# A change to a kernel

A Trainium2 kernel in Tile. Each change is traced through the code before it is run; then its result is given, and at the end why.

## The inputs

From the reference program:

~~~python
D_MODEL = 1024
BATCH = 1
SEQ = 1024
DEPTH = 2
GRID_W = 64
CTX_LEN = 256
N_MIXERS = 2
EPS = 1e-6
S5_GC = 16
S5_G = D_MODEL // S5_GC
S5_P = 64
MLA_H = 16
MLA_NOPE = 64
MLA_ROPE = 32
MLA_V = 64
MLA_QL = D_MODEL // 2
MLA_KVL = D_MODEL // 4
MLA_QK = MLA_NOPE + MLA_ROPE
ROPE_BASE = 10000.0
Q_BLOCK = 128
FFN_HIDDEN = ((8 * D_MODEL + 3 * 256 - 1) // (3 * 256)) * 256
kernel_name = 'hybrid_s5_mla_adaln_prefix_trunk'
_drawn_inputs = setup_inputs
def setup_inputs(seed: int = 0) -> dict:
    key = jax.random.key(seed)
    ks = iter(jax.random.split(key, 64))
    f32 = jnp.float32
    D = D_MODEL
    NA = (DEPTH + 1) // 2
    NB = DEPTH // 2
    def nrm(shape, scale):
        return jax.random.normal(next(ks), shape, f32) * scale
    n = jnp.arange(S5_P, dtype=f32)
    return {
        'x': nrm((BATCH, SEQ, D), 1.0),
        'c': nrm((BATCH, D), 1.0),
        'ctx': nrm((BATCH, CTX_LEN, D), 1.0),
        'c_ctx': nrm((D,), 1.0),
        'mod_w': nrm((DEPTH, D, 6 * D), 0.5 * D ** -0.5),
        'mod_b': nrm((DEPTH, 6 * D), 0.02),
        'norm_mix': 1.0 + nrm((DEPTH, D), 0.02),
        'norm_ffn': 1.0 + nrm((DEPTH, D), 0.02),
        'ffn_w_in': nrm((DEPTH, D, 2 * FFN_HIDDEN), D ** -0.5),
        'ffn_w_out': nrm((DEPTH, FFN_HIDDEN, D), FFN_HIDDEN ** -0.5),
        's5_w_in': nrm((NA, D, D), D ** -0.5),
        's5_A_re': -0.5 + nrm((NA, 2, S5_G, S5_P), 0.01),
        's5_A_im': math.pi * n + nrm((NA, 2, S5_G, S5_P), 0.01),
        's5_log_step': jax.random.uniform(next(ks), (NA, 2, S5_G), f32, math.log(1e-3), math.log(1e-1)),
        's5_B_re': nrm((NA, 2, S5_G, S5_P, S5_GC), (2 * S5_GC) ** -0.5),
        's5_B_im': nrm((NA, 2, S5_G, S5_P, S5_GC), (2 * S5_GC) ** -0.5),
        's5_C_re': nrm((NA, 2, S5_G, S5_GC, S5_P), S5_P ** -0.5),
        's5_C_im': nrm((NA, 2, S5_G, S5_GC, S5_P), S5_P ** -0.5),
        's5_D': nrm((NA, D), 1.0),
        's5_w_glu': nrm((NA, D, 2 * D), D ** -0.5),
        's5_w_out': nrm((NA, D, D), D ** -0.5),
        'mla_w_in': nrm((NB, D, MLA_QL + MLA_KVL + MLA_ROPE), D ** -0.5),
        'mla_q_a_norm': 1.0 + nrm((NB, MLA_QL), 0.02),
        'mla_kv_a_norm': 1.0 + nrm((NB, MLA_KVL), 0.02),
        'mla_w_q_b': nrm((NB, MLA_QL, MLA_H * MLA_QK), MLA_QL ** -0.5),
        'mla_w_kv_b': nrm((NB, MLA_KVL, MLA_H * (MLA_NOPE + MLA_V)), MLA_KVL ** -0.5),
        'mla_q_norm': 1.0 + nrm((NB, MLA_QK), 0.02),
        'mla_k_norm': 1.0 + nrm((NB, MLA_QK), 0.02),
        'mla_w_o': nrm((NB, MLA_H * MLA_V, D), (MLA_H * MLA_V) ** -0.5),
    }
def setup_inputs(seed=0):
    import zlib
    import numpy as np
    out = dict(_drawn_inputs(seed))
    spreads = {}
    factors = {'ctx': 7.948,
     'c_ctx': 3.31,
     'norm_mix': 8.0,
     'norm_ffn': 6.52,
     's5_A_re': 8.0,
     's5_A_im': 3.028,
     's5_log_step': 3.649,
     's5_B_re': 4.44,
     's5_B_im': 4.391,
     's5_C_re': 4.298,
     's5_C_im': 4.118,
     'mla_q_a_norm': 8.0,
     'mla_kv_a_norm': 8.0,
     'mla_w_q_b': 2.831,
     'mla_q_norm': 8.0,
     'mla_k_norm': 8.0}
    for name, (base, spread) in spreads.items():
        noise = np.random.default_rng([zlib.crc32(name.encode()), seed]).standard_normal(out[name].shape)
        drawn = base * np.exp(spread * noise) if base else spread * noise
        out[name] = __import__('jax').numpy.asarray(drawn.astype(out[name].dtype))
    for name, factor in factors.items():
        out[name] = (out[name] * factor).astype(out[name].dtype)
    return out
~~~

## The kernel

This version passes the check below. Parts that the changes do not touch are left out, as marked.

~~~python
import math
import numpy as np
import concourse.bass as bass
import concourse.tile as tile
from concourse import mybir
F32 = mybir.dt.float32
F32R = mybir.dt.float32r
I32 = mybir.dt.int32
AF = mybir.ActivationFunctionType
ALU = mybir.AluOpType
AX = mybir.AxisListType
PSUM = bass.MemoryType.PSUM
DRAM = bass.MemoryType.DRAM
D = 1024
SEQ = 1024
CTX = 256
TB = 8
JC = CTX // TB
JL = SEQ // TB
J = JC + JL
TOK = CTX + SEQ
HID = 2816
NH = HID // 128
G = 64
P = 64
C16 = 16
HEADS = 16
QK = 96
EPS = 1e-6
GRID_W = 64
ROPE = 32
ROPE_BASE = 10000.0
MAGIC = 12582912.0
TWO_PI_DOWN = 6.283185
# ... lines 35 to 38 left out
SCALE = QK ** -0.5
def _units(w):
    k, n = w.shape
    return np.ascontiguousarray(
        w.reshape(k // 128, 128, n // 128, 128).transpose(2, 1, 0, 3)).reshape(n // 128, 128, k)
def _swap_index():
    i = np.arange(ROPE).reshape(2, 2, ROPE // 4)
    return i[:, ::-1].reshape(-1)
def _rope_rows():
    half = ROPE // 2
    n = np.arange(SEQ)
    row = (n // GRID_W).astype(np.float32)
    col = (n % GRID_W).astype(np.float32)
    inv = np.float32(ROPE_BASE) ** (-np.arange(0, half, 2, dtype=np.float32) / np.float32(half))
    ang = np.stack([row[:, None] * inv, col[:, None] * inv], axis=1).astype(np.float32)
    cos, sin = np.cos(ang), np.sin(ang)
    c = np.stack([cos, cos], axis=2).reshape(SEQ, ROPE).T
    s = np.stack([-sin, sin], axis=2).reshape(SEQ, ROPE).T
    order = (8 * np.arange(JL)[None, :] + np.arange(TB)[:, None]).reshape(-1)
    return c[:, order].astype(np.float32), s[:, order].astype(np.float32)
def _constants():
    k = {}
    k["ident"] = np.eye(128, dtype=np.float32)
    idx = np.zeros((128, J), np.float32)
    j = np.arange(J)
    idx[:64] = j
    idx[64:] = np.where(j < JC, JC - 1 - j, J - 1 + JC - j)
    k["idx"] = idx
    dm = np.zeros((128, C16), np.float32)
    for p in range(128):
        if p % 32 < 16:
            dm[p, p % 32] = 1.0
    k["dmask"] = dm
    c, s = _rope_rows()
    one = np.ones((64, SEQ), np.float32)
    k["tq"] = np.stack([np.concatenate([one, c, s]), np.concatenate([c, s, one])], axis=1).reshape(128, 2 * SEQ)
    tk = np.concatenate([c, s, c, s])
    tc_ = np.concatenate([np.ones((ROPE, CTX)), np.zeros((ROPE, CTX))] * 2).astype(np.float32)
    k["tk"] = np.concatenate([tc_, tk], axis=1).astype(np.float32)
    r = np.arange(128)
    m = np.ones((128, 2 * 128), np.float32)
    m[:, 0:128] = ((r[:, None] < 64) & (r[:, None] % 32 == r[None, :] % 32))
    k["sel"] = m
    qs = np.zeros((128, 8), np.float32)
    qs[:96, 0] = 1.0
    qs[:32, 1] = 1.0
    qs[64:, 1] = 1.0
    qs[:64, 2] = 1.0
    qs[64:, 3] = 1.0
    qs[:32, 4] = 1.0
    k["rsel"] = qs
    return k
def _prepare(inp):
# ... lines 92 to 99 left out
    o["cT"] = cc.reshape(2, 8, 128).transpose(2, 1, 0).reshape(128, 16)
    mw = a["mod_w"]
    o["mw0"] = mw[0][:, :2048].reshape(8, 128, 4, 512).transpose(2, 1, 0, 3).reshape(4, 128, 4096)
    o["mt0"] = mw[0][:, 2048:].T.reshape(32, 128, D)
    o["mt1"] = mw[1].T.reshape(48, 128, D)
    o["modb"] = a["mod_b"].reshape(2, 48, 128).transpose(2, 0, 1).reshape(128, 96)
# ... lines 106 to 113 left out
    o["are"] = a["s5_A_re"][0].transpose(0, 2, 1).reshape(128, G)
    o["aim"] = a["s5_A_im"][0].transpose(0, 2, 1).reshape(128, G)
    o["ls"] = np.repeat(a["s5_log_step"][0][:, None, :], P, axis=1).reshape(128, G)
    o["bre"] = a["s5_B_re"][0].transpose(0, 2, 1, 3).reshape(128, G * C16)
    o["bim"] = a["s5_B_im"][0].transpose(0, 2, 1, 3).reshape(128, G * C16)
    o["cre"] = a["s5_C_re"][0].transpose(0, 3, 1, 2).reshape(128, G * C16)
    o["cim"] = a["s5_C_im"][0].transpose(0, 3, 1, 2).reshape(128, G * C16)
    dk = np.zeros((4, 32, 16), np.float32)
    dk[:, :16, :] = a["s5_D"][0].reshape(16, 4, 16).transpose(1, 2, 0)
    o["dk"] = dk.reshape(128, 16)
    w = a["mla_w_in"][0]
    sw = _swap_index()
# ... lines 126 to 149 left out
def trunk(tc, I, out, dbg=None):
    nc = tc.nc
    dbg = dbg or {}
    V, S, Q, T = nc.vector, nc.scalar, nc.gpsimd, nc.tensor
    dma = nc.sync.dma_start
    def mul(o, a, b, e=V):
        e.tensor_tensor(o, a, b, op=ALU.mult)
    def add(o, a, b, e=V):
        e.tensor_tensor(o, a, b, op=ALU.add)
    def sub(o, a, b, e=V):
        e.tensor_tensor(o, a, b, op=ALU.subtract)
    def ts(o, a, s1, s2, o0, o1, e=V):
        e.tensor_scalar(o, a, s1, s2, op0=o0, op1=o1)
    def copy(o, a):
        S.activation(o, a, AF.Copy)
    def split(h, l, x):
        S.activation(h, x, AF.Copy)
        V.tensor_tensor(l, x, h.bitcast(F32), op=ALU.subtract)
    opened = []
    def pool(name, bufs=1, side="left", space=None):
        kw = {} if space is None else {"space": space}
        cm = tc.tile_pool(name=name, bufs=bufs, side=side, reuse_waits="tile", **kw)
        p = cm.__enter__()
        opened.append((p, cm))
        return p
    def close(*ps):
        for p in ps:
            i = [k for k, (q, _) in enumerate(opened) if q is p][0]
            opened.pop(i)[1].__exit__(None, None, None)
    cp = pool("root")
    wp = pool("w", 3)
    dcm = tc.tile_pool(name="dr", bufs=1, space=DRAM)
    dp = dcm.__enter__()
    pp = None
    def psA():
        return pp.tile([128, 2, 512], F32, name="psA", tag="psA", bufs=2)
    def psB(n=4):
        return pp.tile([128, 512], F32, name="psB", tag="psB", bufs=n)
    def load_w(ap, n):
        raw = wp.tile([128, 1024], F32, name="wr", tag="wr")
        h = wp.tile([128, 1024], F32R, name="wh", tag="wh")
        l = wp.tile([128, 1024], F32R, name="wl", tag="wl")
        dma(raw[:, :n * 128], ap)
        split(h[:, :n * 128], l[:, :n * 128], raw[:, :n * 128])
        return h, l
    def mm3(outs, w, xs, nk):
        h, l = w
        for k in range(nk):
            wk = slice(k * 128, k * 128 + 128)
            for i, (ww, part) in enumerate(((l, 0), (h, 1), (h, 0))):
                for n, o in enumerate(outs):
                    T.matmul(o, ww[:, wk], xs(k, n)[part],
                             start=(k == 0 and i == 0), stop=(k == nk - 1 and i == 2))
    def const(name, w, p=cp):
        t = p.tile([128, w], F32, name=name)
        dma(t, I[name])
        return t
    ident = const("ident", 128)
    sel = const("sel", 256)
    ones = sel[:, 128:256]
    modb = const("modb", 96)
# ... lines 211 to 213 left out
    eps = cp.tile([128, 1], F32, name="eps")
    V.memset(eps, EPS)
    hpi = cp.tile([128, 1], F32, name="hpi")
    V.memset(hpi, math.pi / 2)
    magic = cp.tile([128, 1], F32, name="magic")
    V.memset(magic, MAGIC)
    modv = [cp.tile([128, 48, 2], F32, name=f"mod{l}") for l in range(2)]
    amul = cp.tile([128, 4, 8, 2], F32, name="amul")
    def mod_bias(l, i0, i1):
        add(modv[l][:, i0:i1, :], modv[l][:, i0:i1, :],
            modb[:, l * 48 + i0:l * 48 + i1, None].to_broadcast([128, i1 - i0, 2]))
    def mod_gain(l, half):
        i = (1 if half == 0 else 4) * 8
        n = 2 * l + half
        V.scalar_tensor_tensor(amul[:, n], modv[l][:, i:i + 8, :], 1.0,
                               gn[:, n * 8:n * 8 + 8, None].to_broadcast([128, 8, 2]),
                               op0=ALU.add, op1=ALU.mult)
    def mshift(l, half, ft, v):
        return modv[l][:, (0 if half == 0 else 24) + ft, v:v + 1]
    def mgate(l, half, ft, v):
        return modv[l][:, (16 if half == 0 else 40) + ft, v:v + 1]
    def rstd_of(p, sq_fns, dim, ncol, nsub, pst):
        acc = p.tile([128, ncol], F32, name="acc", tag="nacc", bufs=1)
        for i, f in enumerate(sq_fns):
            if i == 0:
                f(acc)
            else:
                sq = p.tile([128, ncol], F32, name="sq", tag="ns", bufs=3)
                f(sq)
                add(acc, acc, sq)
        pt = pst()
        w = ncol // nsub
        for n in range(nsub):
            T.matmul(pt[:, n, :w], ones, acc[:, n * w:n * w + w], start=True, stop=True)
        r = p.tile([128, ncol], F32, name="rst", tag="nr", bufs=1)
        S.activation(acc.rearrange("p (n w) -> p n w", n=nsub), pt[:, :nsub, :w], AF.Sqrt,
                     bias=eps, scale=1.0 / dim)
        V.reciprocal(r, acc)
        return r
    def modnorm(p, xs, ncol, nsub, ranges, l, half, outs, pst, shape=lambda t: t):
        def sqf(x):
            return lambda o: S.activation(shape(o), x, AF.Square)
        r = rstd_of(p, [sqf(x) for x in xs], D, ncol, nsub, pst)
        for ft in range(8):
            t = p.tile([128, ncol], F32, name="nt", tag="ns", bufs=3)
            mul(shape(t), xs[ft], shape(r))
            for view, v in ranges:
                ts(view(t), view(t), amul[:, 2 * l + half, ft, v:v + 1], mshift(l, half, ft, v),
                   ALU.mult, ALU.add)
            o = outs(ft)
            split(o[:, 0, :ncol], o[:, 1, :ncol], t)
    def mixed(t):
        return t.rearrange("p (t j) -> p t j", j=J)
    R0 = ((lambda t: mixed(t)[:, :, 0:JC], 1), (lambda t: mixed(t)[:, :, JC:J], 0))
    RL = ((lambda t: t, 0),)
    RC = ((lambda t: t, 1),)
    def hl_of(tiles, w):
        return lambda k, n: (tiles[k][:, 0, n * w:n * w + w], tiles[k][:, 1, n * w:n * w + w])
    ubd = [dp.tile([128, TOK], F32, name=f"ub{f}") for f in range(8)]
    ybd = [dp.tile([128, TOK], F32, name=f"yb{f}") for f in range(8)]
    ktd = [dp.tile([8, 32, 240], F32, name=f"kd{f}") for f in range(8)]
    xld = dp.tile([128, 8, SEQ], F32, name="xld")
    qd = dp.tile([HEADS, 2, 128, 2, 512], F32, name="qd")
    kd = dp.tile([HEADS, 128, 2, TOK], F32, name="kdr")
    vd = dp.tile([HEADS, 128, 10, 128], F32, name="vd")
    rkd = dp.tile([10, HEADS, 128], F32, name="rkd")
    rsd = dp.tile([HEADS, SEQ], F32, name="rsd")
    od = dp.tile([HEADS, 2, 128, 512], F32, name="od")
    pp = pool("ps0", 4, space=PSUM)
    sp = pool("s5p")
    r8 = sp.tile([128, G], F32, name="r8")
    f8 = sp.tile([128, G], F32, name="f8")
    bp = [sp.tile([128, TB, G], F32, name=n) for n in ("bpr", "bpi")]
    cpw = [sp.tile([128, TB, G], F32, name=n) for n in ("cpr", "cpi")]
    bbr = sp.tile([128, G + 1, C16], F32, name="bbr")
    bbi = sp.tile([128, G + 1, C16], F32, name="bbi")
    ccr = sp.tile([128, G, C16], F32, name="ccr")
    cni = sp.tile([128, G, C16], F32, name="cni")
    def frac(o, y, n):
        ts(n, y, MAGIC, MAGIC, ALU.add, ALU.subtract)
        sub(o, y, n)
    def trig(c, s, f, a, sign=1.0):
        S.activation(a, f, AF.Abs)
        S.activation(s, f, AF.Sin, scale=sign * TWO_PI_DOWN)
        S.activation(c, a, AF.Sin, scale=-TWO_PI_DOWN, bias=hpi)
    def mod_first(st):
        cT = st.tile([128, 8, 2], F32, name="cT")
        dma(cT.rearrange("p a b -> p (a b)"), I["cT"])
        S.activation(cT, cT, AF.Silu)
        m2 = st.tile([2, 2048], F32, name="m2")
        for n in range(4):
            pt = psB()
            for k in range(8):
                if k % 4 == 0:
                    mw = st.tile([128, 4, 512], F32, name="mw", bufs=3)
                    dma(mw.rearrange("p a b -> p (a b)"), I["mw0"][n][:, k * 512:k * 512 + 2048])
                T.matmul(pt[0:2, :], cT[:, k, :], mw[:, k % 4, :], start=k == 0, stop=k == 7)
            copy(m2[:, n * 512:n * 512 + 512], pt[0:2, :])
        pt = psB()
        for i in range(16):
            T.transpose(pt[:, 2 * i:2 * i + 2], m2[0:2, i * 128:i * 128 + 128], ident[0:2, 0:2])
        add(modv[0][:, 0:16, :], pt[:, :32].rearrange("p (a b) -> p a b", b=2),
            modb[:, 0:16, None].to_broadcast([128, 16, 2]))
        mod_gain(0, 0)
    def discretise(st):
        W = G
        def small(name, dt=F32):
            return st.tile([128, W], dt, name=name)
        are, aim, ls = small("are"), small("aim"), small("ls")
# ... lines 323 to 327 left out
        def tanh_exp(o, x):
            S.activation(t1, x, AF.Tanh, scale=0.5)
            ts(t2, t1, -1.0, 1.0, ALU.mult, ALU.add)
            V.reciprocal(t2, t2)
            ts(t1, t1, 1.0, 1.0, ALU.mult, ALU.add)
            mul(o, t1, t2)
# ... lines 334 to 353 left out
        pr = st.tile([128, 9, W], F32, name="pr")
        pi = st.tile([128, 9, W], F32, name="pi")
# ... lines 356 to 366 left out
        m1 = st.tile([128, 8, W], F32, name="m1")
        m3_ = st.tile([128, 8, W], F32, name="m3")
# ... lines 369 to 379 left out
        qr = st.tile([128, 8, W], F32, name="qr")
        qi = st.tile([128, 8, W], F32, name="qi")
# ... lines 382 to 389 left out
        for o, x in zip(bp, (qr, qi)):
            V.tensor_copy(o[0:64], x[0:64, ::-1, :])
            S.activation(o[64:128], x[64:128], AF.Copy)
        for o, x in zip(cpw, (pr, pi)):
            S.activation(o[0:64], x[0:64, 1:9], AF.Copy)
            V.tensor_copy(o[64:128], x[64:128, 8:0:-1, :])
        den, cr, ci, li = small("den"), small("cr"), small("ci"), aim
        mul(den, la, la)
        mul(t1, li, li)
# ... lines 399 to 411 left out
        gh = G // 2
        for g0 in (0, gh):
            bre = st.tile([128, gh, C16], F32, name="bre")
            bim = st.tile([128, gh, C16], F32, name="bim")
            tb = st.tile([128, gh, C16], F32, name="tb")
# ... lines 417 to 429 left out
        S.activation(cni, cni, AF.Copy, scale=-1.0)
    hp = pool("s5h", 8, "right")
    st = pool("st")
    def w_in_chunk(c, xc):
        h = []
        def outs(ft):
            o = hp.tile([128, 2, 640], F32R, name="h")
            h.append(o)
            return o
        modnorm(st, [xc[:, f] for f in range(8)], 640, 2, R0, 0, 0, outs, psA)
        return h
    def w_in_mm(c, h):
        for m in range(8):
            w = load_w(I["swi"][m], 8)
            pt = psA()
            mm3([pt[:, 0, :320], pt[:, 1, :320]], w, hl_of(h, 320), 8)
            ut = hp.tile([128, 640], F32, name="ut", bufs=2)
            copy(ut.rearrange("p (n w) -> p n w", n=2), pt[:, :, :320])
            dma(ubd[m][:, c * 640:c * 640 + 640], ut)
    def load_x(c):
        x = st.tile([128, 8, 640], F32, name="xc", bufs=1)
        for f in range(0, 8, 2):
            dma(x[:, f:f + 2], I["xT"][:, f:f + 2, c * 640:c * 640 + 640])
        return x
    x = load_x(0)
    mod_first(st)
    h = w_in_chunk(0, x)
    discretise(st)
    w_in_mm(0, h)
    h = w_in_chunk(1, load_x(1))
    w_in_mm(1, h)
    close(st, hp)
    idx = const("idx", J, sp)
    dmask = const("dmask", C16, sp)
    dk = const("dk", 16, sp)
    gp = pool("gr", 2)
    def stacks(g0):
        sh = [128, 4, TB, C16]
        def pw(t):
            return t.rearrange("p t g -> p g t")[:, g0:g0 + 4, :, None].to_broadcast(sh)
        def cf(t):
            return t[:, g0:g0 + 4, None, :].to_broadcast(sh)
        def one(name, p0, x0, p1, x1, sg, e, nb):
            a = gp.tile(sh, F32, name=name, tag=name, bufs=nb)
            u = gp.tile(sh, F32, name="su", tag="su" + ("v" if e is V else "q"), bufs=1)
            mul(a, pw(p0), cf(x0), e)
            mul(u, pw(p1), cf(x1), e)
            e.tensor_tensor(a, a, u, op=sg)
            return a
# ... lines 479 to 482 left out
        bt = []
        for x_, n in ((br_, "btr"), (bi_, "bti")):
# ... lines 485 to 487 left out
            b = gp.tile([128, 512], F32, name=n, tag=n, bufs=3)
            copy(b, pt)
            bt.append(b)
        crf = cr_.rearrange("p g t c -> p g (t c)")
        cmf = cm_.rearrange("p g t c -> p g (t c)")
        pt, pt2 = psB(), psB()
        pairs = ((bbr, crf, ccr), (bbi, cmf, cni))
        for s in range(4):
            g = g0 + s
            for lo, hi, oc, cc_ in ((0, 128, 112, None), (0, 64, 128, 0), (64, 128, 0, 16)):
                for i, (bb, cx, c0) in enumerate(pairs):
                    lh = bb[lo:hi, g:g + 2, :].rearrange("p a b -> p (a b)")
                    rh = c0[:, g, :] if cc_ is None else cx[lo:hi, s, cc_:cc_ + 112]
                    o = (pt2 if oc == 128 else pt)[32 * s:32 * s + 32]
                    T.matmul(o[:, oc:oc + (16 if cc_ is None else 112)], lh, rh,
                             start=i == 0, stop=i == 1, tile_position=(lo, 32 * s))
        kt = gp.tile([128, 240], F32, name="kt")
        copy(kt[:, 0:128], pt[:, 0:128])
        copy(kt[:, 128:240], pt2[:, 128:240])
        V.scalar_tensor_tensor(kt[:, 112:128], dmask, dk[:, g0 // 4:g0 // 4 + 1], kt[:, 112:128],
                               op0=ALU.mult, op1=ALU.add)
        dma(ktd[g0 // 8][g0 % 8:g0 % 8 + 4].rearrange("s c k -> (s c) k"), kt)
        return bt, crf, cmf
    def tables(g0):
        ty = gp.tile([128, 4, J], F32, name="ty", bufs=1)
        tn = gp.tile([128, 4, J], F32, name="tn", bufs=1)
        tcs = gp.tile([128, 4, J], F32, name="tcs")
        tsn = gp.tile([128, 4, J], F32, name="tsn")
        for i in range(4):
            S.activation(ty[:, i], idx, AF.Copy, scale=f8[:, g0 + i:g0 + i + 1])
        S.activation(tn, ty, AF.Identity, bias=magic)
        V.scalar_tensor_tensor(ty, tn, MAGIC, ty, op0=ALU.subtract, op1=ALU.subtract)
        trig(tcs, tsn, ty, tn, -1.0)
        return tcs, tsn
    sh4 = [128, 2, 2, J]
    def pair_a(g0, i0, stk, tab, ug):
        bt, crf, cmf = stk
        va = psA()
        for i in range(2):
            s = i0 + i
            for part in range(2):
                T.matmul(va[:, i, part * J:part * J + J], bt[part][:, s * 128:s * 128 + 128],
                         ug[:, (g0 + s) % 8], start=True, stop=True)
        vv = va[:, :, :2 * J].rearrange("p g (r j) -> p g r j", r=2)
        cb = tab[0][:, i0:i0 + 2]
        sb = tab[1][:, i0:i0 + 2]
        pc = gp.tile(sh4, F32, name="pc", bufs=2)
        pq = gp.tile(sh4, F32, name="pq", bufs=2)
        mul(pc, vv, cb[:, :, None, :].to_broadcast(sh4))
        mul(pq, vv, sb[:, :, None, :].to_broadcast(sh4))
        w = gp.tile([128, 2, 2, J + 1], F32, name="ww", bufs=3)
        add(w[:, 0, :, :J], pc[:, :, 0], pq[:, :, 1], Q)
        sub(w[:, 1, :, :J], pc[:, :, 1], pq[:, :, 0], Q)
        S.activation(w[64:128, :, :, J:J + 1], w[64:128, :, :, 0:1], AF.Copy)
        z = gp.tile(sh4, F32, name="zz", bufs=3)
        Q.memset(z[0:64, :, :, 0:1], 0.0)
        Q.memset(z[64:128, :, :, JC - 1:JC], 0.0)
        for part in range(2):
            for i in range(2):
                g = g0 + i0 + i
                def scan(o, x_, lo, n, init):
                    V.tensor_tensor_scan(o, r8[lo:lo + 64, g:g + 1].to_broadcast([64, n]), x_,
                                         init, op0=ALU.mult, op1=ALU.add)
                zf, zb = z[0:64, part, i], z[64:128, part, i]
                wf, wb = w[0:64, part, i], w[64:128, part, i]
                scan(zf[:, 1:J], wf[:, 0:J - 1], 0, J - 1, 0.0)
                scan(zb[:, 0:JC - 1][:, ::-1], wb[:, 1:JC][:, ::-1], 64, JC - 1, 0.0)
                scan(zb[:, JC:J][:, ::-1], wb[:, JC + 1:J + 1][:, ::-1], 64, JL, zb[:, 0:1])
        qc = gp.tile(sh4, F32, name="qc", bufs=2)
        qs = gp.tile(sh4, F32, name="qs", bufs=2)
        mul(qc, z, cb[:, None].to_broadcast(sh4))
        mul(qs, z, sb[:, None].to_broadcast(sh4))
        hs = gp.tile(sh4, F32, name="hs", bufs=3)
        sub(hs[:, 0], qc[:, 0], qs[:, 1], Q)
        add(hs[:, 1], qc[:, 1], qs[:, 0], Q)
        return hs
    def pair_b(g0, i0, stk, hs, ug, mt, gy):
        bt, crf, cmf = stk
        py = psB()
        for i in range(2):
            s = i0 + i
            gl = (g0 + s) % 8
            o = py[:, i * J:i * J + J]
            T.matmul(o, mt[:, gl], ug[:, gl], start=True, stop=False)
            T.matmul(o, crf[:, s], hs[:, 0, i], start=False, stop=False)
            T.matmul(o, cmf[:, s], hs[:, 1, i], start=False, stop=True)
        gl = (g0 + i0) % 8
        S.activation(gy[:, gl:gl + 2], py[:, :2 * J].rearrange("p (g j) -> p g j", g=2), AF.Gelu_apprx_tanh)
    for ft in range(8):
        ug = gp.tile([128, 8, J], F32, name="ug")
# ... lines 578 to 580 left out
        gy = gp.tile([128, 8, J], F32, name="gy")
        stk = [stacks(ft * 8), stacks(ft * 8 + 4)]
        mt = gp.tile([128, 8, 128], F32, name="mt")
# ... lines 584 to 594 left out
    xp = pool("x0")
    x = xp.tile([128, 8, TOK], F32, name="x")
    hl = pool("hl0", 17)
    s0 = pool("s0")
    sbc = s0.tile([128, 2, 1024], F32, name="sbc")
# ... lines 600 to 602 left out
    def mod_row(l, i, vecs=(0, 1)):
        w = wp.tile([128, 1024], F32, name="wr", tag="wr")
        dma(w, I["mt0"][i - 16] if l == 0 else I["mt1"][i])
        for v in vecs:
            scr = s0.tile([128, 1024], F32, name="scr", tag="scr", bufs=1)
            V.scalar_tensor_tensor(scr, w, 1.0, sbc[:, v, :], op0=ALU.mult, op1=ALU.mult,
                                   accum_out=modv[l][:, i, v:v + 1])
    def hlt():
        return hl.tile([128, 2, 640], F32R, name="hl", tag="hl")
    for f in range(8):
        dma(x[:, f], I["xT"][:, f])
    def resid0(m, pv, c0, half):
        for n in range(2):
            for v, js in ((1, slice(0, JC)), (0, slice(JC, J))):
                xv = mixed(x[:, m, c0 + n * 320:c0 + n * 320 + 320])[:, :, js]
                V.scalar_tensor_tensor(xv, mixed(pv[:, n])[:, :, js], mgate(0, half, m, v), xv,
                                       op0=ALU.mult, op1=ALU.add)
    def halves(t):
        return t.rearrange("p (n w) -> p n w", n=2)
    for c in range(2):
        c0 = c * 640
        gyt = []
        for ft in range(8):
            raw = s0.tile([128, 4, J], F32, name="gr", tag="gr", bufs=2)
# ... lines 627 to 633 left out
        for m in range(8):
# ... lines 635 to 640 left out
            sg = s0.tile([128, 2, 320], F32, name="sg", tag="sg", bufs=2)
# ... lines 642 to 659 left out
    if dbg.get("stop") == 2:
        dma(dbg["x"], x)
        return
    def ffn(p, hlt, l, h, nsub, w, resid_to, groups, pst, extra=lambda i: None):
        def hidden(i):
            pts = []
            for m in (i, NH + i):
                wt = load_w(I[f"fi{l}"][m], 8)
                pt = pst()
                mm3([pt[:, n, :w] for n in range(nsub)], wt, hl_of(h, w), 8)
                pts.append(pt[:, :nsub, :w])
            sg = p.tile([128, nsub, w], F32, name="sg", tag="sg", bufs=2)
            S.activation(sg, pts[0], AF.Silu)
            mul(sg, pts[1], sg)
            o = hlt()
            split(o[:, 0].rearrange("p (n w) -> p n w", n=nsub),
                  o[:, 1].rearrange("p (n w) -> p n w", n=nsub), sg)
            extra(i)
            return o
        def project(i0, tiles):
            n_ = len(tiles)
            for m in range(8):
                wt = load_w(I[f"fo{l}"][m][:, i0 * 128:(i0 + n_) * 128], n_)
                pt = pst()
                mm3([pt[:, n, :w] for n in range(nsub)], wt, hl_of(tiles, w), n_)
                resid_to(m, pt[:, :nsub, :w], i0 + n_ == NH)
        i0 = 0
        pend = None
        for gsz in groups:
            tiles = [hidden(i0)]
            if pend:
                project(*pend)
            for i in range(1, gsz):
                tiles.append(hidden(i0 + i))
            pend = (i0, tiles)
            i0 += gsz
        project(*pend)
    for c in range(2):
        h = []
        def houts(ft):
            o = hlt()
            h.append(o)
            return o
# ... lines 703 to 722 left out
    if dbg.get("stop") == 3:
        dma(dbg["x"], x)
        return
# ... lines 726 to 729 left out
    pp = pool("ps1", 8, space=PSUM)
    def psN():
        return psB(8).rearrange("p (n w) -> p n w", n=1)
    qa = pool("qa", 1, "right")
    scq = cp.tile([128, HEADS, 8], F32, name="scq")
    rsum = cp.tile([128, HEADS, 8], F32, name="rsum")
    qan = [qa.tile([128, 2, SEQ], F32R, name=f"qan{k}") for k in range(4)]
    ckn = qa.tile([128, 2, 2, TOK], F32R, name="ckn")
    krot = qa.tile([128, TOK], F32, name="krot")
    pess = qa.tile([128, 10], F32, name="pess")
# ... lines 740 to 742 left out
    for ci_, (c0, ncol) in enumerate(((0, 256), (256, 512), (768, 512))):
        nt = TB if ci_ == 0 else 4
        h = []
        def houts(ft):
            o = mp.tile([128, 2, 512], F32R, name="hm", tag="hm", bufs=9)
            h.append(o)
            return o
# ... lines 750 to 755 left out
        def proj(m):
            wt = load_w(I["wi"][m], 8)
            pt = psB(8)
            mm3([pt[:, :ncol]], wt, lambda k, n: (h[k][:, 0, :ncol], h[k][:, 1, :ncol]), 8)
            return pt[:, :ncol]
        def low_rank(ms, dim, g0, dst):
            raws = []
            for m in ms:
                pt = proj(m)
                t = mp.tile([128, 512], F32, name="lr", tag="lr", bufs=5)[:, :ncol]
                copy(t, pt)
                raws.append(t)
            r = rstd_of(mp, [(lambda o, t=t: S.activation(o, t, AF.Square)) for t in raws], dim, ncol, 1, psN)
            for i, t in enumerate(raws):
                V.scalar_tensor_tensor(t, t, gm[:, g0 + i:g0 + i + 1], r, op0=ALU.mult, op1=ALU.mult)
                split(*dst(i), t)
        low_rank((4, 5), 256, 8, lambda i: (ckn[:, i, 0, c0:c0 + ncol], ckn[:, i, 1, c0:c0 + ncol]))
        pt = proj(6)
        sq = mp.tile([128, 512], F32, name="sq", tag="ns", bufs=3)[:, :ncol]
        S.activation(sq, pt, AF.Square)
        pk = mp.tile([128, 512], F32, name="lr", tag="lr", bufs=5)[:, :ncol]
# ... lines 777 to 789 left out
    tq = mp.tile([128, 2, SEQ], F32, name="tq")
    dma(tq.rearrange("p a b -> p (a b)"), I["tq"])
    kss = mp.tile([128, 10, HEADS], F32, name="kss")
    kraw = []
    for hp_ in range(8):
        wt = load_w(I["wk"][hp_], 2)
        kr = mp.tile([128, TOK], F32, name=f"kraw{hp_}")
        kraw.append(kr)
        pss = psB(8)
        for c0, ncol in ((0, 512), (512, 512), (1024, 256)):
# ... lines 800 to 803 left out
            sq = mp.tile([128, 512], F32, name="sq", tag="sq", bufs=3)
# ... lines 805 to 810 left out
    S.activation(kss, kss, AF.Sqrt, bias=eps, scale=1.0 / QK)
    V.reciprocal(kss, kss)
    rt = mp.tile([128, 2, 128], F32, name="rt")
    ksf = kss.rearrange("p a b -> p (a b)")
    pt = psB(8)
# ... lines 816 to 821 left out
    def values_proj(hg):
        wt = load_w(I["wv"][hg], 4)
        vt = mp.tile([128, 10, 4, 128], F32R, name="vt", bufs=1)
# ... lines 825 to 837 left out
    def keys_out(hp_):
        rb = mp.tile([128, TOK], F32, name="rb", bufs=1)
        rw = mp.tile([128, TOK], F32, name="rw", bufs=1)
# ... lines 841 to 848 left out
        for lo, t in ((0, rb), (64, rw)):
            o = mp.tile([128, 2, TOK], F32R, name="ko", bufs=1)
# ... lines 851 to 854 left out
    def queries_out(hd):
# ... lines 856 to 858 left out
        for hf in range(2):
# ... lines 860 to 862 left out
            sq = mp.tile([128, 512], F32, name="sq", tag="sq", bufs=3)
            S.activation(sq, pt, AF.Square)
            qf = mp.tile([128, 512], F32, name="qf", bufs=2)
            V.scalar_tensor_tensor(qf, pt, gm[:, par:par + 1], tq[:, par, cs_], op0=ALU.mult, op1=ALU.mult)
            qt = mp.tile([128, 2, 512], F32R, name="qt", bufs=2)
# ... lines 868 to 879 left out
    S.activation(scq, scq, AF.Sqrt, bias=eps, scale=1.0 / QK)
# ... lines 881 to 884 left out
    pp = pool("ps2", 2, space=PSUM)
    at = pool("at")
    kv = {}
    def load_kv(hd):
        kt = at.tile([128, 2, TOK], F32R, name="kt", bufs=2)
        dma(kt.bitcast(F32), kd[hd])
        vt = at.tile([128, 10, 128], F32R, name="vt", bufs=2)
        dma(vt.bitcast(F32), vd[hd])
        kv[hd] = kt, vt
    def scores(hd, i, qt):
        kt = kv[hd][0]
        pa = pp.tile([128, 3, 512], F32, name="psS", tag="psS", bufs=2)
# ... lines 897 to 901 left out
        mx = at.tile([128, 2], F32, name="mx", bufs=4)
# ... lines 903 to 905 left out
        p = at.tile([128, TOK], F32, name="p", bufs=10)
        S.activation(p, flat, AF.Exp, bias=mx[:, 1:2], scale=sc, accum_out=rsum[:, hd, i:i + 1])
        return p
    def key_tile(u, k):
        hd, ps, _ = u
        tp = pp.tile([128, 512], F32, name="psT", tag="psT", bufs=1)
        for b in range(4):
            T.transpose(tp[:, b * 128:b * 128 + 128], ps[b][:, k * 128:k * 128 + 128], ident)
        pf = at.tile([128, 512], F32, name="pf", bufs=5)
        ph_ = at.tile([128, 512], F32R, name="ph", bufs=5)
        pl_ = at.tile([128, 512], F32R, name="pl", bufs=5)
        copy(pf, tp)
        V.tensor_copy(ph_, pf)
        sub(pl_, pf, ph_.bitcast(F32), Q)
        return ph_, pl_
    units = [(hd, hf) for hd in range(HEADS) for hf in range(2)]
    def new_unit(n):
        hd, hf = units[n]
        if hf == 0 and hd + 1 < HEADS:
            load_kv(hd + 1)
        qt = at.tile([128, 2, 512], F32R, name="qt", bufs=3)
        dma(qt.bitcast(F32), qd[hd, hf])
        return hd, [], qt
# ... lines 929 to 932 left out
    for n, (hd, hf) in enumerate(units):
        nxt = new_unit(n + 1) if n + 1 < len(units) else None
        po = pp.tile([128, 512], F32, name="psO", tag="psO", bufs=1)
        pend = []
        def pv(k, hl_):
            for part in range(2):
                T.matmul(po, kv[hd][1][:, k], hl_[part], start=k == 0 and part == 0, stop=k == 9 and part == 1)
# ... lines 940 to 948 left out
        ot = at.tile([128, 512], F32, name="ot", bufs=2)
# ... lines 950 to 954 left out
    pt = pp.tile([128, 512], F32, name="psT", tag="psT", bufs=1)
    T.transpose(pt[:, 0:128], rsf, ident)
    rt = at.tile([128, 128], F32, name="rt", bufs=1)
# ... lines 958 to 960 left out
    pp = pool("ps3", 8, space=PSUM)
    xp = pool("x1")
    hl = pool("hl1", 18)
    s1 = pool("s1")
    x = xp.tile([128, 8, SEQ], F32, name="xl")
    def hlt1():
        return hl.tile([128, 2, 512], F32R, name="hl", tag="hl")
    for f in range(8):
        dma(x[:, f], xld[:, f])
    for c in range(2):
        cs_ = slice(c * 512, c * 512 + 512)
        ot = []
        for f in range(8):
            oa = s1.tile([128, 512], F32, name="oa", bufs=2)
            ob = s1.tile([128, 512], F32, name="ob", bufs=2)
            rb = s1.tile([128, 512], F32, name="rb", bufs=2)
# ... lines 977 to 992 left out
    if dbg.get("stop") == 4:
        dma(dbg["x"], x)
        return
    for c in range(2):
        cs_ = slice(c * 512, c * 512 + 512)
        h = []
        def houts1(ft):
            o = hlt1()
            h.append(o)
            return o
        modnorm(s1, [x[:, f, cs_] for f in range(8)], 512, 1, RL, 1, 1, houts1, psN)
        def resid1(m, pv_, last, cs_=cs_):
            V.scalar_tensor_tensor(x[:, m, cs_], pv_[:, 0], mgate(1, 1, m, 0), x[:, m, cs_],
                                   op0=ALU.mult, op1=ALU.add)
            if last:
                dma(out[:, m, cs_], x[:, m, cs_])
        ffn(s1, hlt1, 1, h, 1, 512, resid1, (6, 6, 5, 5), psN)
    close(s1, hl, xp, pp, wp, cp)
    dcm.__exit__(None, None, None)
def kernel(**inputs):
    import concourse.bacc as _bacc
    import concourse.tile as _tile
    from concourse.bass_utils import run_bass_kernel_spmd as _run
    arrays = {f"in_{n}": v for n, v in _prepare(inputs).items()}
    nc = _bacc.Bacc("TRN2", target_bir_lowering=False, num_devices=1)
    I = {n[3:]: nc.dram_tensor(n, v.shape, mybir.dt.from_np(v.dtype), kind="ExternalInput").ap()
         for n, v in arrays.items()}
    out = nc.dram_tensor("out", (128, 8, SEQ), F32, kind="ExternalOutput").ap()
    with _tile.TileContext(nc) as tc:
        trunk(tc, I, out)
    r = _run(nc, [arrays], core_ids=[0])
    o = np.asarray(r.results[0]["out"])
    return np.ascontiguousarray(
        o.transpose(2, 1, 0).reshape(TB, JL, D).transpose(1, 0, 2).reshape(1, SEQ, D))
~~~

## The check

Each version is built for the chip and then run in the instruction-level simulator with its race detector on. The run must end, and the outputs must be finite and agree with the reference within bounds. A version can fail by a data race, a semaphore race, a deadlock, NaN or inf, wrong values, a read of memory that it has not written, or a refusal by the build. The simulator fills memory that was never written with NaN and refuses most reads of bytes that still belong to an earlier tile. Tile gives a tile its slot at its first write; tiles of one tag take their slots in the order in which the code first writes them, while other ready work may be reordered; a deadlock over slots is found when the kernel is built.

## Change 1, to the kernel above

~~~diff
--- before.py
+++ after.py
@@ -59,11 +59,9 @@
 def _constants():
     k = {}
     k["ident"] = np.eye(128, dtype=np.float32)
-    idx = np.zeros((128, J), np.float32)
     j = np.arange(J)
-    idx[:64] = j
-    idx[64:] = np.where(j < JC, JC - 1 - j, J - 1 + JC - j)
-    k["idx"] = idx
+    steps = np.stack([j, np.where(j < JC, JC - 1 - j, J - 1 + JC - j)]).astype(np.float32)
+    k["idx"] = np.broadcast_to(steps.reshape(1, 2 * J), (128, 2 * J))
     dm = np.zeros((128, C16), np.float32)
     for p in range(128):
         if p % 32 < 16:
@@ -99,7 +97,7 @@
     o["cc"] = cc
     o["cT"] = cc.reshape(2, 8, 128).transpose(2, 1, 0).reshape(128, 16)
     mw = a["mod_w"]
-    o["mw0"] = mw[0][:, :2048].reshape(8, 128, 4, 512).transpose(2, 1, 0, 3).reshape(4, 128, 4096)
+    o["mw0"] = mw[0][:, :2048].reshape(8, 128, 2048)
     o["mt0"] = mw[0][:, 2048:].T.reshape(32, 128, D)
     o["mt1"] = mw[1].T.reshape(48, 128, D)
     o["modb"] = a["mod_b"].reshape(2, 48, 128).transpose(2, 0, 1).reshape(128, 96)
@@ -111,15 +109,18 @@
     o["swi"] = _units(a["s5_w_in"][0])
     o["swg"] = _units(a["s5_w_glu"][0])
     o["swo"] = _units(a["s5_w_out"][0])
-    o["are"] = a["s5_A_re"][0].transpose(0, 2, 1).reshape(128, G)
-    o["aim"] = a["s5_A_im"][0].transpose(0, 2, 1).reshape(128, G)
-    o["ls"] = np.repeat(a["s5_log_step"][0][:, None, :], P, axis=1).reshape(128, G)
-    o["bre"] = a["s5_B_re"][0].transpose(0, 2, 1, 3).reshape(128, G * C16)
-    o["bim"] = a["s5_B_im"][0].transpose(0, 2, 1, 3).reshape(128, G * C16)
-    o["cre"] = a["s5_C_re"][0].transpose(0, 3, 1, 2).reshape(128, G * C16)
-    o["cim"] = a["s5_C_im"][0].transpose(0, 3, 1, 2).reshape(128, G * C16)
-    dk = np.zeros((4, 32, 16), np.float32)
-    dk[:, :16, :] = a["s5_D"][0].reshape(16, 4, 16).transpose(1, 2, 0)
+    def states(v, perm):
+        v = v.reshape((2, G // 2, 2) + v.shape[2:]).transpose(perm)
+        return v.reshape(128, -1)
+    o["are"] = states(a["s5_A_re"][0], (2, 3, 1, 0))
+    o["aim"] = states(a["s5_A_im"][0], (2, 3, 1, 0))
+    o["ls"] = states(np.repeat(a["s5_log_step"][0][:, :, None], P, axis=2), (2, 3, 1, 0))
+    o["bre"] = states(a["s5_B_re"][0], (2, 3, 1, 0, 4))
+    o["bim"] = states(a["s5_B_im"][0], (2, 3, 1, 0, 4))
+    o["cre"] = states(a["s5_C_re"][0], (2, 4, 1, 0, 3))
+    o["cim"] = states(a["s5_C_im"][0], (2, 4, 1, 0, 3))
+    dk = np.zeros((2, 2, 32, 16), np.float32)
+    dk[:, :, :16, :] = a["s5_D"][0].reshape(16, 2, 2, 16).transpose(2, 1, 3, 0)
     o["dk"] = dk.reshape(128, 16)
     w = a["mla_w_in"][0]
     sw = _swap_index()
@@ -176,6 +177,10 @@
         for p in ps:
             i = [k for k, (q, _) in enumerate(opened) if q is p][0]
             opened.pop(i)[1].__exit__(None, None, None)
+    def finish():
+        for p in [q for q, _ in reversed(opened)]:
+            close(p)
+        dcm.__exit__(None, None, None)
     cp = pool("root")
     wp = pool("w", 3)
     dcm = tc.tile_pool(name="dr", bufs=1, space=DRAM)
@@ -300,20 +305,23 @@
         cT = st.tile([128, 8, 2], F32, name="cT")
         dma(cT.rearrange("p a b -> p (a b)"), I["cT"])
         S.activation(cT, cT, AF.Silu)
-        m2 = st.tile([2, 2048], F32, name="m2")
+        m2 = st.tile([128, 512], F32, name="m2")
+        Q.memset(m2, 0.0)
+        pts = [psB() for _ in range(4)]
+        for k in range(8):
+            mw = st.tile([128, 2048], F32, name="mw", bufs=2)
+            dma(mw, I["mw0"][k])
+            for n in range(4):
+                T.matmul(pts[n][32 * n:32 * n + 2, :], cT[:, k, :], mw[:, n * 512:n * 512 + 512],
+                         start=k == 0, stop=k == 7, tile_position=(0, 32 * n))
         for n in range(4):
-            pt = psB()
-            for k in range(8):
-                if k % 4 == 0:
-                    mw = st.tile([128, 4, 512], F32, name="mw", bufs=3)
-                    dma(mw.rearrange("p a b -> p (a b)"), I["mw0"][n][:, k * 512:k * 512 + 2048])
-                T.matmul(pt[0:2, :], cT[:, k, :], mw[:, k % 4, :], start=k == 0, stop=k == 7)
-            copy(m2[:, n * 512:n * 512 + 512], pt[0:2, :])
+            copy(m2[32 * n:32 * n + 2], pts[n][32 * n:32 * n + 2, :])
         pt = psB()
-        for i in range(16):
-            T.transpose(pt[:, 2 * i:2 * i + 2], m2[0:2, i * 128:i * 128 + 128], ident[0:2, 0:2])
-        add(modv[0][:, 0:16, :], pt[:, :32].rearrange("p (a b) -> p a b", b=2),
-            modb[:, 0:16, None].to_broadcast([128, 16, 2]))
+        for i in range(4):
+            T.transpose(pt[:, i * 128:i * 128 + 128], m2[:, i * 128:i * 128 + 128], ident)
+        add(modv[0][:, 0:16, :].rearrange("p (n q) v -> p q n v", q=4),
+            pt.rearrange("p (q n r) -> p q n r", q=4, n=4)[:, :, :, 0:2],
+            modb[:, 0:16, None].rearrange("p (n q) v -> p q n v", q=4).to_broadcast([128, 4, 4, 2]))
         mod_gain(0, 0)
     def discretise(st):
         W = G
@@ -387,12 +395,14 @@
         mul(m1, pi[:, 0:8], c8b)
         mul(m3_, pr[:, 0:8], s8b)
         sub(qi, m1, m3_)
+        def by_d(t, d):
+            return t.rearrange("p t (r d) -> p t r d", d=2)[:, :, :, d]
         for o, x in zip(bp, (qr, qi)):
-            V.tensor_copy(o[0:64], x[0:64, ::-1, :])
-            S.activation(o[64:128], x[64:128], AF.Copy)
+            V.tensor_copy(by_d(o, 0), by_d(x, 0)[:, ::-1])
+            copy(by_d(o, 1), by_d(x, 1))
         for o, x in zip(cpw, (pr, pi)):
-            S.activation(o[0:64], x[0:64, 1:9], AF.Copy)
-            V.tensor_copy(o[64:128], x[64:128, 8:0:-1, :])
+            copy(by_d(o, 0), by_d(x, 0)[:, 1:9])
+            V.tensor_copy(by_d(o, 1), by_d(x, 1)[:, 8:0:-1])
         den, cr, ci, li = small("den"), small("cr"), small("ci"), aim
         mul(den, la, la)
         mul(t1, li, li)
@@ -409,8 +419,8 @@
         mul(ci, ci, den)
         Q.memset(bbr[:, G], 0.0)
         Q.memset(bbi[:, G], 0.0)
-        gh = G // 2
-        for g0 in (0, gh):
+        gh = G // 4
+        for g0 in range(0, G, gh):
             bre = st.tile([128, gh, C16], F32, name="bre")
             bim = st.tile([128, gh, C16], F32, name="bim")
             tb = st.tile([128, gh, C16], F32, name="tb")
@@ -430,13 +440,19 @@
         S.activation(cni, cni, AF.Copy, scale=-1.0)
     hp = pool("s5h", 8, "right")
     st = pool("st")
-    def w_in_chunk(c, xc):
+    def w_in_stats(xc):
+        r = rstd_of(st, [(lambda o, f=f: S.activation(o, xc[:, f], AF.Square)) for f in range(8)], D, 640, 2, psA)
+        for f in range(8):
+            mul(xc[:, f], xc[:, f], r, (V, Q)[f % 2])
+    def w_in_apply(xc):
         h = []
-        def outs(ft):
+        for f in range(8):
+            t = xc[:, f]
+            for view, v in R0:
+                ts(view(t), view(t), amul[:, 0, f, v:v + 1], mshift(0, 0, f, v), ALU.mult, ALU.add)
             o = hp.tile([128, 2, 640], F32R, name="h")
+            split(o[:, 0], o[:, 1], t)
             h.append(o)
-            return o
-        modnorm(st, [xc[:, f] for f in range(8)], 640, 2, R0, 0, 0, outs, psA)
         return h
     def w_in_mm(c, h):
         for m in range(8):
@@ -447,19 +463,22 @@
             copy(ut.rearrange("p (n w) -> p n w", n=2), pt[:, :, :320])
             dma(ubd[m][:, c * 640:c * 640 + 640], ut)
     def load_x(c):
-        x = st.tile([128, 8, 640], F32, name="xc", bufs=1)
+        x = st.tile([128, 8, 640], F32, name="xc", bufs=2)
         for f in range(0, 8, 2):
             dma(x[:, f:f + 2], I["xT"][:, f:f + 2, c * 640:c * 640 + 640])
         return x
     x = load_x(0)
+    w_in_stats(x)
     mod_first(st)
-    h = w_in_chunk(0, x)
+    h = w_in_apply(x)
     discretise(st)
+    x = load_x(1)
+    w_in_stats(x)
     w_in_mm(0, h)
-    h = w_in_chunk(1, load_x(1))
+    h = w_in_apply(x)
     w_in_mm(1, h)
     close(st, hp)
-    idx = const("idx", J, sp)
+    idx = const("idx", 2 * J, sp)
     dmask = const("dmask", C16, sp)
     dk = const("dk", 16, sp)
     gp = pool("gr", 2)
@@ -492,18 +511,25 @@
         cmf = cm_.rearrange("p g t c -> p g (t c)")
         pt, pt2 = psB(), psB()
         pairs = ((bbr, crf, ccr), (bbi, cmf, cni))
-        for s in range(4):
-            g = g0 + s
-            for lo, hi, oc, cc_ in ((0, 128, 112, None), (0, 64, 128, 0), (64, 128, 0, 16)):
-                for i, (bb, cx, c0) in enumerate(pairs):
-                    lh = bb[lo:hi, g:g + 2, :].rearrange("p a b -> p (a b)")
-                    rh = c0[:, g, :] if cc_ is None else cx[lo:hi, s, cc_:cc_ + 112]
-                    o = (pt2 if oc == 128 else pt)[32 * s:32 * s + 32]
-                    T.matmul(o[:, oc:oc + (16 if cc_ is None else 112)], lh, rh,
-                             start=i == 0, stop=i == 1, tile_position=(lo, 32 * s))
+        for gi in range(2):
+            rows = slice(64 * gi, 64 * gi + 64)
+            for prl in range(2):
+                slot = 32 * (2 * gi + prl)
+                o = (pt, pt2)[gi][slot:slot + 32]
+                pos = (64 * gi, slot)
+                for d, oc, c0 in ((0, 128, 0), (1, 0, 16)):
+                    q = 2 * prl + d
+                    for i, (bb, cx, _) in enumerate(pairs):
+                        T.matmul(o[:, oc:oc + 112], bb[rows, g0 + q:g0 + q + 2, :].rearrange("p a b -> p (a b)"),
+                                 cx[rows, q, c0:c0 + 112], start=i == 0, stop=i == 1, tile_position=pos)
+                for i in range(4):
+                    q = 2 * prl + i // 2
+                    bb, _, c0 = pairs[i % 2]
+                    T.matmul(o[:, 112:128], bb[rows, g0 + q:g0 + q + 2, :].rearrange("p a b -> p (a b)"),
+                             c0[rows, g0 + q, :], start=i == 0, stop=i == 3, tile_position=pos)
         kt = gp.tile([128, 240], F32, name="kt")
-        copy(kt[:, 0:128], pt[:, 0:128])
-        copy(kt[:, 128:240], pt2[:, 128:240])
+        copy(kt[0:64], pt[0:64, :240])
+        copy(kt[64:128], pt2[64:128, :240])
         V.scalar_tensor_tensor(kt[:, 112:128], dmask, dk[:, g0 // 4:g0 // 4 + 1], kt[:, 112:128],
                                op0=ALU.mult, op1=ALU.add)
         dma(ktd[g0 // 8][g0 % 8:g0 % 8 + 4].rearrange("s c k -> (s c) k"), kt)
@@ -514,7 +540,7 @@
         tcs = gp.tile([128, 4, J], F32, name="tcs")
         tsn = gp.tile([128, 4, J], F32, name="tsn")
         for i in range(4):
-            S.activation(ty[:, i], idx, AF.Copy, scale=f8[:, g0 + i:g0 + i + 1])
+            S.activation(ty[:, i], idx[:, (i % 2) * J:(i % 2) * J + J], AF.Copy, scale=f8[:, g0 + i:g0 + i + 1])
         S.activation(tn, ty, AF.Identity, bias=magic)
         V.scalar_tensor_tensor(ty, tn, MAGIC, ty, op0=ALU.subtract, op1=ALU.subtract)
         trig(tcs, tsn, ty, tn, -1.0)
@@ -523,11 +549,12 @@
     def pair_a(g0, i0, stk, tab, ug):
         bt, crf, cmf = stk
         va = psA()
-        for i in range(2):
-            s = i0 + i
+        for d in range(2):
             for part in range(2):
-                T.matmul(va[:, i, part * J:part * J + J], bt[part][:, s * 128:s * 128 + 128],
-                         ug[:, (g0 + s) % 8], start=True, stop=True)
+                for gi in range(2):
+                    c0 = (i0 + d) * 128 + 64 * gi
+                    T.matmul(va[64 * gi:64 * gi + 64, d, part * J:part * J + J], bt[part][:, c0:c0 + 64],
+                             ug[:, (g0 + i0 + gi) % 8], start=True, stop=True, tile_position=(0, 64 * gi))
         vv = va[:, :, :2 * J].rearrange("p g (r j) -> p g r j", r=2)
         cb = tab[0][:, i0:i0 + 2]
         sb = tab[1][:, i0:i0 + 2]
@@ -538,21 +565,18 @@
         w = gp.tile([128, 2, 2, J + 1], F32, name="ww", bufs=3)
         add(w[:, 0, :, :J], pc[:, :, 0], pq[:, :, 1], Q)
         sub(w[:, 1, :, :J], pc[:, :, 1], pq[:, :, 0], Q)
-        S.activation(w[64:128, :, :, J:J + 1], w[64:128, :, :, 0:1], AF.Copy)
+        copy(w[:, :, 1, J:J + 1], w[:, :, 1, 0:1])
         z = gp.tile(sh4, F32, name="zz", bufs=3)
-        Q.memset(z[0:64, :, :, 0:1], 0.0)
-        Q.memset(z[64:128, :, :, JC - 1:JC], 0.0)
+        Q.memset(z[:, :, 0, 0:1], 0.0)
+        Q.memset(z[:, :, 1, JC - 1:JC], 0.0)
         for part in range(2):
-            for i in range(2):
-                g = g0 + i0 + i
-                def scan(o, x_, lo, n, init):
-                    V.tensor_tensor_scan(o, r8[lo:lo + 64, g:g + 1].to_broadcast([64, n]), x_,
-                                         init, op0=ALU.mult, op1=ALU.add)
-                zf, zb = z[0:64, part, i], z[64:128, part, i]
-                wf, wb = w[0:64, part, i], w[64:128, part, i]
-                scan(zf[:, 1:J], wf[:, 0:J - 1], 0, J - 1, 0.0)
-                scan(zb[:, 0:JC - 1][:, ::-1], wb[:, 1:JC][:, ::-1], 64, JC - 1, 0.0)
-                scan(zb[:, JC:J][:, ::-1], wb[:, JC + 1:J + 1][:, ::-1], 64, JL, zb[:, 0:1])
+            def scan(o, x_, d, n, init):
+                V.tensor_tensor_scan(o, r8[:, g0 + i0 + d:g0 + i0 + d + 1].to_broadcast([128, n]), x_,
+                                     init, op0=ALU.mult, op1=ALU.add)
+            zf, zb, wf, wb = z[:, part, 0], z[:, part, 1], w[:, part, 0], w[:, part, 1]
+            scan(zf[:, 1:J], wf[:, 0:J - 1], 0, J - 1, 0.0)
+            scan(zb[:, 0:JC - 1][:, ::-1], wb[:, 1:JC][:, ::-1], 1, JC - 1, 0.0)
+            scan(zb[:, JC:J][:, ::-1], wb[:, JC + 1:J + 1][:, ::-1], 1, JL, zb[:, 0:1])
         qc = gp.tile(sh4, F32, name="qc", bufs=2)
         qs = gp.tile(sh4, F32, name="qs", bufs=2)
         mul(qc, z, cb[:, None].to_broadcast(sh4))
@@ -563,16 +587,16 @@
         return hs
     def pair_b(g0, i0, stk, hs, ug, mt, gy):
         bt, crf, cmf = stk
-        py = psB()
-        for i in range(2):
-            s = i0 + i
-            gl = (g0 + s) % 8
-            o = py[:, i * J:i * J + J]
-            T.matmul(o, mt[:, gl], ug[:, gl], start=True, stop=False)
-            T.matmul(o, crf[:, s], hs[:, 0, i], start=False, stop=False)
-            T.matmul(o, cmf[:, s], hs[:, 1, i], start=False, stop=True)
-        gl = (g0 + i0) % 8
-        S.activation(gy[:, gl:gl + 2], py[:, :2 * J].rearrange("p (g j) -> p g j", g=2), AF.Gelu_apprx_tanh)
+        for gi in range(2):
+            rows = slice(64 * gi, 64 * gi + 64)
+            gl = (g0 + i0 + gi) % 8
+            o = psB()[:, :J]
+            T.matmul(o, mt[:, (g0 % 8) + 2 * gi + i0 // 2], ug[:, gl], start=True, stop=False)
+            for i in range(4):
+                d, cx = i // 2, (crf, cmf)[i % 2]
+                T.matmul(o, cx[rows, i0 + d], hs[rows, i % 2, d], start=False, stop=i == 3,
+                         tile_position=(64 * gi, 0))
+            S.activation(gy[:, gl], o, AF.Gelu_apprx_tanh)
     for ft in range(8):
         ug = gp.tile([128, 8, J], F32, name="ug")
         src = ubd[ft].rearrange("(g c) (t j) -> t c g j", g=8, t=TB)
@@ -659,7 +683,7 @@
             resid0(m, pt[:, :, :320], c0, 0)
     if dbg.get("stop") == 2:
         dma(dbg["x"], x)
-        return
+        return finish()
     def ffn(p, hlt, l, h, nsub, w, resid_to, groups, pst, extra=lambda i: None):
         def hidden(i):
             pts = []
@@ -722,7 +746,7 @@
     close(s0, hl)
     if dbg.get("stop") == 3:
         dma(dbg["x"], x)
-        return
+        return finish()
     for f in range(8):
         dma(xld[:, f].rearrange("p (t j) -> p t j", t=TB),
             x[:, f].rearrange("p (t j) -> p t j", t=TB)[:, :, JC:J])
@@ -992,7 +1016,7 @@
                                    op0=ALU.mult, op1=ALU.add)
     if dbg.get("stop") == 4:
         dma(dbg["x"], x)
-        return
+        return finish()
     for c in range(2):
         cs_ = slice(c * 512, c * 512 + 512)
         h = []
@@ -1007,8 +1031,7 @@
             if last:
                 dma(out[:, m, cs_], x[:, m, cs_])
         ffn(s1, hlt1, 1, h, 1, 512, resid1, (6, 6, 5, 5), psN)
-    close(s1, hl, xp, pp, wp, cp)
-    dcm.__exit__(None, None, None)
+    finish()
 def kernel(**inputs):
     import concourse.bacc as _bacc
     import concourse.tile as _tile
~~~

### Trace

1. The hunks, in order.
- `idx` becomes [128, 2J]: forward steps, then backward steps, on every partition.
- `mw0` becomes [8, 128, 2048], one k tile per index.
- `states` puts partition = (gi, p) and column = 2·pair + d, with g = 2·pair + gi. `dk` is permuted.
- `finish()` closes the remaining pools in reverse order.
- `mod_first`: `m2` [128, 512] with a memset, four live `psB` tiles, `mw` [128, 2048] with bufs=2, four transposes.
- `discretise`: direction chosen by column through `by_d`; `gh` 32 → 16.
- `w_in_stats` and `w_in_apply` replace `modnorm` and work in place; `xc` bufs 1 → 2.
- `stacks`, `tables`, `pair_a`, `pair_b` are reindexed; `pair_b` takes two `psB` tiles.

2. `mod_first` slots. `psB` has `bufs=4`, and `pts` takes all four. With `psA` at 2 × 2 banks the total stays 8. The fifth `psB()` is first written by the transposes. These read `m2`, written by the copies that release `pts`. Does anything hold a slot that those copies need? They need only their own matmuls, so no cycle forms.

3. `mod_first` values. `pts[n]` partitions 32n..32n+1 take columns n·512.. of the first 2048 outputs over k = 0..7. The column position 32n equals the start partition, which the Trainium skill, "TensorE: Matmul & The Clock Gate", demands; it allows 0/32/64/96. `Q.memset(m2, 0.0)` covers the rows the copies skip, so the full transposes read written bytes. Then `pt[p, q·128 + 32n + v]` is output n·512 + q·128 + p, tile i = 4n + q. That matches `"p (n q) v -> p q n v"` with r = 32 sliced to 0:2. The add has one PSUM input and three free dims.

4. Norm order. `w_in_stats(x)` scales `xc` in place; GpSimd touches SBUF only. `w_in_apply` reads `amul[:, 0]` and `mshift(0, 0, ..)`, written earlier by `mod_gain(0, 0)` and the add. `amul[:, 0]` equals the old `2*l + half`. For chunk 1, `xc` takes slot 1, and `nr` (bufs=1) is free after chunk 0's muls. Tag `h` has 8 slots: chunk 1's splits wait on `w_in_mm(0, h)`, which needs `psA`, `ut` and `wp` slots, none held by chunk 1 beyond the short `rstd_of` use. That order can be met.

5. Space in `st`, per partition. `xc` +20 KiB. `mw` 3 × 8 → 2 × 8, −8 KiB. `m2` 8 → 2, −6 KiB. `bre`, `bim`, `tb` 2 → 1 each, −3 KiB. Net +3 KiB. `idx` adds 640 bytes in `sp`. The totals depend on left-out tiles of `discretise` and cannot be formed.

6. Layout in `discretise`. The printed part is elementwise over the 128 partitions and the 64 columns. `by_d` maps the old partition halves onto even and odd columns, with the same reversals: `::-1` for d = 0 of `bp`, `8:0:-1` for d = 1 of `cpw`. The loop body over `g0` is left out; it was already sized by `gh`. `tables` uses `idx` half i % 2 for column g0 + i, whose d is i % 2 since g0 is a multiple of 4.

7. Which groups do the columns name? Column c = 2·pair + d holds groups 2·pair and 2·pair + 1. `stacks(g0)` takes columns g0..g0+3, pairs g0/2 and g0/2 + 1, groups g0 + 2·prl + gi. For g0 = 0 these are 0..3, for g0 = 60 they are 60..63. The global group range agrees with `ug[:, g % 8]`.

8. `stacks` PSUM. gi = 0: rows 0:64, slots 0 and 32, tile `pt`. gi = 1: rows 64:128, slots 64 and 96, tile `pt2`. Each row tile has its own bank, which meets the rule of the Trainium skill, "PSUM — Partial Sum Buffer", that different row tiles do not access one bank at the same time. Inside one quadrant the groups 128:240, 0:112 and 112:128 run one after another. Each `start` clears bits only after the previous group has stopped, and the data remain. All of `:240` is written in every slot, so `copy(kt[0:64], pt[0:64, :240])` and its twin read written bytes. The last `lh` is `bb[rows, 63:65]`, where column G is memset.

9. `stacks` values. d = 0 goes to `oc` 128 with `cx[.., 0:112]`, d = 1 to `oc` 0 with `16:128`, as the old halves did. The centre sums both directions over four matmuls, replacing K = 128, with `c0[rows, g0 + q]` on matching rows. Output rows 0:16 of each slot come from column g0 + q; rows 16:32 are a neighbour's, finite, and outside `dmask`. Slot s = 2·gi + prl holds group g0 + 2·prl + gi.

10. Does `dk` follow that slot order? `reshape(16, 2, 2, 16)` is (blk, prl, gi, c); `transpose(2, 1, 3, 0)` gives (gi, prl, c, blk). The partition is gi·64 + prl·32 + c, equal to 32·s + c. It agrees.

11. Does `mt` follow? `ktd` index g0 % 8 + s now holds the permuted group. `pair_b` reads `mt[:, g0%8 + 2*gi + i0//2]`: g0 = 4, i0 = 2, gi = 0 gives 5, slot s = 1, group 4 + 2 + 0 = 6, and `gl` = 6. The lines that load `mt` from `ktd` and call the pairs are left out.

12. `pair_a`. `bt` block s holds the transpose of column g0 + s, with the old partitions (gi, p) as its columns; the transposing lines are left out. `c0 = (i0 + d)·128 + 64·gi` picks group gi of that column, against `ug` group g0 + i0 + gi. Outputs land at partitions 64·gi, position (0, 64·gi), all K = 128, so one row tile. Bank d, columns 0:320, are written on all 128 partitions. `vv` is (p, d, part, j), and `cb` index i0 + d matches.

13. Scans. `w` and `z` are (part, d, j). The copy fills `w[:, :, 1, 160]` from column 0. Forward: `z[..0, 0]` memset, 1:160 scanned from `wf` 0:159. Backward: 31 memset, 0:31 and 32:160 scanned, the last seeded by `zb[:, 0:1]`, written by the preceding scan. `w[:, :, 0, J]` is unwritten, and no read reaches it. All inputs start at partition 0. `cb[:, None]` broadcasts over part, leaving d aligned.

14. `pair_b`, the riskiest place. In one bank a K = 128 matmul is followed by four K = 64 matmuls at row 64·gi. Can two row tiles of one tiling mode write one bank? All four share one row position, and each gi calls `psB()` for its own bank; the measured collision concerns different row tiles of one mode. The full-array matmul occupies every row group, and matmuls start and complete in program order. `cx[rows, i0 + d]` and `hs[rows, part, d]` start on the same partition as the position. One group per bank, `start` on the first only. Across mode changes the Trainium skill does not say more.

15. `finish()` closes s1, hl, xp, pp, then wp and cp, the old order, provided the left-out lines closed the earlier pools.

16. Weighing. No index, slot or unwritten read fails in the printed lines. The remaining risks rank as: a bank conflict between the full and half-row matmuls in `pair_b`, a space refusal from the +3 KiB, a mismatch in left-out lines. `o = psB()[:, :J]` inside the gi loop keeps only the two half-row tiles apart; the first risk rests on the program order of step 14. The forecast is a pass.

Verdict before the run: it passes the check (chance of passing: 66 in 100).

### Result

The version passed the check.

## Why change 1 passed

A near version failed with a data race:

~~~text
PsumBankConflict: PSUM bank conflict (core 0): PE WRITE(psB_239) and the earlier PE WRITE(psB_239) both use PSUM bank 4, partitions 0-31, and nothing orders them: the earlier instruction is PE instruction #38 and engine PE is only synchronized with PE instructions through #32. PSUM collision: two Tensor Engine matmuls from different row tiles (stationary operands at SBUF partitions 0 and 32, tiling mode 32x128) write the same PSUM bank quadrant (partitions 0-127 and 0-127) without ordering. The PE array runs different row tiles of one tiling mode concurrently; on trn2 this is NRT error 1004 (PSUM_COLLISION) at 4 or more fp32 columns per matmul and silently wrong sums at 1-2 columns.
[cut]
~~~

From that version to this one (the hunks that bear on the fault; 5 others are left out):

~~~diff
--- before.py
+++ after.py
@@ -303,4 +307,5 @@
         S.activation(cT, cT, AF.Silu)
         m2 = st.tile([128, 512], F32, name="m2")
+        Q.memset(m2, 0.0)
         pts = [psB() for _ in range(4)]
         for k in range(8):
@@ -313,9 +318,9 @@
             copy(m2[32 * n:32 * n + 2], pts[n][32 * n:32 * n + 2, :])
         pt = psB()
-        for i in range(16):
-            r = slice(32 * (i // 4), 32 * (i // 4) + 2)
-            T.transpose(pt[:, 2 * i:2 * i + 2], m2[r, (i % 4) * 128:(i % 4) * 128 + 128], ident[r, r])
-        add(modv[0][:, 0:16, :], pt[:, :32].rearrange("p (a b) -> p a b", b=2),
-            modb[:, 0:16, None].to_broadcast([128, 16, 2]))
+        for i in range(4):
+            T.transpose(pt[:, i * 128:i * 128 + 128], m2[:, i * 128:i * 128 + 128], ident)
+        add(modv[0][:, 0:16, :].rearrange("p (n q) v -> p q n v", q=4),
+            pt.rearrange("p (q n r) -> p q n r", q=4, n=4)[:, :, :, 0:2],
+            modb[:, 0:16, None].rearrange("p (n q) v -> p q n v", q=4).to_broadcast([128, 4, 4, 2]))
         mod_gain(0, 0)
     def discretise(st):
~~~

The tightest place is the transposes in `mod_first`. The change moves the four result pairs to partitions 32n of `m2`. The near version kept sixteen small transposes, reading `m2[r, ...]` and `ident[r, r]` with `r` starting at 0, 32, 64 and 96, all into one `pt = psB()`, one bank. The message names row tiles at partitions 0 and 32; the pair is likely one transpose with `i // 4` = 0 and one with `i // 4` = 1.

The rule comes from the Trainium skill, "PSUM — Partial Sum Buffer", and the message agrees with it: TensorE writes from different row tiles of one tiling mode must not share a bank and quadrant without ordering. The kernel before the change also put sixteen transposes into one bank, but all read `m2[0:2, ...]` with `ident[0:2, 0:2]`, a single row tile.

The line that holds this version is `T.transpose(pt[:, i * 128:i * 128 + 128], m2[:, i * 128:i * 128 + 128], ident)`: four transposes over all 128 partitions, one row tile. They read the 120 rows that the copies skip, which `Q.memset(m2, 0.0)` writes first (without it: not run). Result pair n lands at column q·128 + 32n, which the `[:, :, :, 0:2]` view picks. On the chip: not run.

The trace in hindsight. The forecast was right. Step 3 came nearest the deciding lines: it checked the memset and the index 4n + q, but did not ask whether the transposes into one bank share a row tile. That rule was applied only in steps 8, 12 and 14, and `pair_b` was ranked riskiest. The result settles that the net +3 KiB in `st` fits and that the left-out lines match the new layout. It shows the checker accepts the full and half-row matmuls in one bank of `pair_b`; the chip is not run. Steps 5, 6, 11, 12 and 15 rested on left-out lines.

To carry over. When a change moves TensorE operands to new start partitions, list for every PSUM tile the row position of each matmul and transpose that writes it. Different row tiles of one tiling mode must not write one bank and quadrant without ordering: separate banks serve, or the work recast as full 128-partition instructions over fully written inputs.
